# Rebalancing the one-hot row construction between the scalar and vector engines in the expert-gating stage

A Trainium2 kernel in raw Bass, reviewed for correctness before it was run.

## The reference

~~~python
import math
import jax, jax.numpy as jnp
from jax import lax
import numpy as np
D_MODEL = 1024
BATCH = 1
SEQ = 256
DEPTH = 2
EPS = 1e-6
MIX_DIM = D_MODEL
CONV_DIM = MIX_DIM // 2
CONV_GROUPS = 8
CONV_K = 3
LSTM_HEADS = 4
LSTM_DIM = MIX_DIM - CONV_DIM
LSTM_DH = LSTM_DIM // LSTM_HEADS
CHUNK = 128
OFF_XIN = 0
OFF_B = OFF_XIN + CONV_DIM
OFF_C = OFF_B + CONV_DIM
OFF_Q = OFF_C + CONV_DIM
OFF_K = OFF_Q + LSTM_DIM
OFF_V = OFF_K + LSTM_DIM
OFF_O = OFF_V + LSTM_DIM
OFF_IF = OFF_O + LSTM_DIM
IN_COLS = OFF_IF + 2 * LSTM_HEADS
N_MEM = 256
X_HEADS = 4
X_DH = D_MODEL // X_HEADS
P_HEADS = 8
N_KEYS = 128
N_EXPERTS = N_KEYS * N_KEYS
P_QDIM = 256
P_HALF = P_QDIM // 2
TOPK = 16
PEER_BLOCK = 128
kernel_name = 'hybrid_conv_mlstm_peer_block'
def rms_norm(x, g):
    xf = x.astype(jnp.float32)
    y = xf * lax.rsqrt(jnp.mean(xf * xf, axis=-1, keepdims=True) + EPS)
    return (y * g.astype(jnp.float32)).astype(x.dtype)
def mlstm_chunkwise(q, k, v, i_pre, f_pre):
    B, S, H, DH = q.shape
    NC = S // CHUNK
    f32 = jnp.float32
    def to_chunks(a):
        return a.astype(f32).reshape(B, NC, CHUNK, H, DH).transpose(1, 0, 3, 2, 4)
    def gate_chunks(a):
        return a.astype(f32).reshape(B, NC, CHUNK, H).transpose(1, 0, 3, 2)
    qc = to_chunks(q)
    kc = to_chunks(k) * (DH ** -0.5)
    vc = to_chunks(v)
    ig = gate_chunks(i_pre)
    bcum = jnp.cumsum(jax.nn.log_sigmoid(gate_chunks(f_pre)), axis=-1)
    mask = jnp.tril(jnp.ones((CHUNK, CHUNK), dtype=bool))
    def step(carry, inp):
        C, n, m = carry
        q_, k_, v_, i_, b_ = inp
        D = b_[..., :, None] - b_[..., None, :] + i_[..., None, :]
        D = jnp.where(mask, D, -jnp.inf)
        inter = b_ + m[..., None]
        m_t = jnp.maximum(inter, jnp.max(D, axis=-1))
        Dw = jnp.exp(D - m_t[..., None])
        iw = jnp.exp(inter - m_t)
        s = jnp.einsum('bhtd,bhsd->bhts', q_, k_) * Dw
        num = jnp.einsum('bhts,bhsv->bhtv', s, v_) + iw[..., None] * jnp.einsum('bhvk,bhtk->bhtv', C, q_)
        den = jnp.sum(s, axis=-1) + iw * jnp.einsum('bhtk,bhk->bht', q_, n)
        h = num / jnp.maximum(jnp.abs(den), jnp.exp(-m_t))[..., None]
        bL = b_[..., -1]
        gsum = bL[..., None] - b_ + i_
        m_new = jnp.maximum(bL + m, jnp.max(gsum, axis=-1))
        wdec = jnp.exp(bL + m - m_new)
        ws = jnp.exp(gsum - m_new[..., None])
        C_new = wdec[..., None, None] * C + jnp.einsum('bhsv,bhsk->bhvk', v_ * ws[..., None], k_)
        n_new = wdec[..., None] * n + jnp.einsum('bhs,bhsk->bhk', ws, k_)
        return (C_new, n_new, m_new), h
    init = (jnp.zeros((B, H, DH, DH), f32), jnp.zeros((B, H, DH), f32), jnp.zeros((B, H), f32))
    _, hs = lax.scan(step, init, (qc, kc, vc, ig, bcum))
    return hs.transpose(1, 0, 3, 2, 4).reshape(B, S, H, DH)
def hybrid_mixer(h, w_in, b_if, conv_w, conv_b, g_head, w_out):
    B, S, _ = h.shape
    z = h @ w_in
    xin = z[..., OFF_XIN:OFF_B]
    bg = z[..., OFF_B:OFF_C]
    cg = z[..., OFF_C:OFF_Q]
    q = z[..., OFF_Q:OFF_K].reshape(B, S, LSTM_HEADS, LSTM_DH)
    k = z[..., OFF_K:OFF_V].reshape(B, S, LSTM_HEADS, LSTM_DH)
    v = z[..., OFF_V:OFF_O].reshape(B, S, LSTM_HEADS, LSTM_DH)
    o = jax.nn.sigmoid(z[..., OFF_O:OFF_IF])
    gates = z[..., OFF_IF:] + b_if
    i_pre = gates[..., :LSTM_HEADS]
    f_pre = gates[..., LSTM_HEADS:]
    u = cg * xin
    c = lax.conv_general_dilated(u, conv_w[:, None, :], window_strides=(1,), padding=[(CONV_K - 1, 0)],
                                 dimension_numbers=('NWC', 'WIO', 'NWC'), feature_group_count=CONV_DIM)
    y_conv = bg * (c + conv_b)
    ht = mlstm_chunkwise(q, k, v, i_pre, f_pre).reshape(B, S, LSTM_DIM)
    hl = (o.astype(jnp.float32) * ht).reshape(B, S, LSTM_HEADS, LSTM_DH)
    hl = hl * lax.rsqrt(jnp.mean(hl * hl, axis=-1, keepdims=True) + EPS)
    y_lstm = (hl.reshape(B, S, LSTM_DIM) * g_head.astype(jnp.float32)).astype(h.dtype)
    return jnp.concatenate([y_conv, y_lstm], axis=-1) @ w_out
def memory_cross_attention(h, memn, w_xq, w_xk, w_xv, w_xo):
    B, S, _ = h.shape
    q = (h @ w_xq).reshape(B, S, X_HEADS, X_DH)
    k = (memn @ w_xk).reshape(B, N_MEM, X_HEADS, X_DH)
    v = (memn @ w_xv).reshape(B, N_MEM, X_HEADS, X_DH)
    s = jnp.einsum('bshd,bmhd->bhsm', q, k).astype(jnp.float32) * (X_DH ** -0.5)
    p = jax.nn.softmax(s, axis=-1).astype(h.dtype)
    out = jnp.einsum('bhsm,bmhd->bshd', p, v).reshape(B, S, D_MODEL)
    return out @ w_xo
def peer_ffn(h, w_pq, sub_keys, u_experts, v_experts):
    B, S, D = h.shape
    blocks = h.reshape(-1, PEER_BLOCK, D)
    def block(xb):
        q = (xb @ w_pq).reshape(PEER_BLOCK, P_HEADS, 2, P_HALF)
        sc = jnp.einsum('thpc,hpkc->thpk', q, sub_keys)
        sv, si = lax.top_k(sc, TOPK)
        cand = (sv[..., 0, :, None] + sv[..., 1, None, :]).reshape(PEER_BLOCK, P_HEADS, TOPK * TOPK)
        cid = (si[..., 0, :, None] * N_KEYS + si[..., 1, None, :]).reshape(PEER_BLOCK, P_HEADS, TOPK * TOPK)
        fv, fi = lax.top_k(cand, TOPK)
        eid = jnp.take_along_axis(cid, fi, axis=-1)
        g = jax.nn.softmax(fv.astype(jnp.float32), axis=-1).astype(xb.dtype)
        ue = jnp.take(u_experts, eid, axis=0)
        ve = jnp.take(v_experts, eid, axis=0)
        a = jax.nn.gelu(jnp.einsum('thkd,td->thk', ue, xb), approximate=False)
        return jnp.einsum('thk,thkd->td', g * a, ve)
    return lax.map(block, blocks).reshape(B, S, D)
def setup_inputs(seed: int = 0) -> dict:
    key = jax.random.key(seed)
    ks = jax.random.split(key, 24)
    def nrm(k, shape, scale):
        return jax.random.normal(k, shape, jnp.float32) * scale
    x = nrm(ks[0], (BATCH, SEQ, D_MODEL), 1.0)
    mem = nrm(ks[1], (BATCH, N_MEM, D_MODEL), 1.0)
    g_mix = 1.0 + nrm(ks[2], (DEPTH, D_MODEL), 0.02)
    w_in = nrm(ks[3], (DEPTH, D_MODEL, IN_COLS), D_MODEL ** -0.5)
    b_i = nrm(ks[4], (DEPTH, LSTM_HEADS), 0.1)
    b_f = 3.0 + nrm(ks[5], (DEPTH, LSTM_HEADS), 0.1)
    b_if = jnp.concatenate([b_i, b_f], axis=-1)
    conv_w = nrm(ks[6], (DEPTH, CONV_K, CONV_DIM), CONV_K ** -0.5)
    conv_b = nrm(ks[7], (DEPTH, CONV_DIM), 0.02)
    g_head = 1.0 + nrm(ks[8], (DEPTH, LSTM_DIM), 0.02)
    w_out = nrm(ks[9], (DEPTH, MIX_DIM, D_MODEL), MIX_DIM ** -0.5)
    g_xattn = 1.0 + nrm(ks[10], (DEPTH, D_MODEL), 0.02)
    g_mem = 1.0 + nrm(ks[11], (DEPTH, D_MODEL), 0.02)
    w_xq = nrm(ks[12], (DEPTH, D_MODEL, D_MODEL), D_MODEL ** -0.5)
    w_xk = nrm(ks[13], (DEPTH, D_MODEL, D_MODEL), D_MODEL ** -0.5)
    w_xv = nrm(ks[14], (DEPTH, D_MODEL, D_MODEL), D_MODEL ** -0.5)
    w_xo = nrm(ks[15], (DEPTH, D_MODEL, D_MODEL), D_MODEL ** -0.5)
    g_ffn = 1.0 + nrm(ks[16], (DEPTH, D_MODEL), 0.02)
    w_pq = nrm(ks[17], (DEPTH, D_MODEL, P_HEADS * P_QDIM), D_MODEL ** -0.5)
    sub_keys = nrm(ks[18], (DEPTH, P_HEADS, 2, N_KEYS, P_HALF), P_HALF ** -0.5)
    u_experts = nrm(ks[19], (DEPTH, N_EXPERTS, D_MODEL), D_MODEL ** -0.5)
    v_experts = nrm(ks[20], (DEPTH, N_EXPERTS, D_MODEL), 0.25)
    g_final = 1.0 + nrm(ks[21], (D_MODEL,), 0.02)
    return {'x': x, 'mem': mem, 'g_mix': g_mix, 'w_in': w_in, 'b_if': b_if, 'conv_w': conv_w,
            'conv_b': conv_b, 'g_head': g_head, 'w_out': w_out, 'g_xattn': g_xattn, 'g_mem': g_mem,
            'w_xq': w_xq, 'w_xk': w_xk, 'w_xv': w_xv, 'w_xo': w_xo, 'g_ffn': g_ffn, 'w_pq': w_pq,
            'sub_keys': sub_keys, 'u_experts': u_experts, 'v_experts': v_experts, 'g_final': g_final}
def reference(x, mem, g_mix, w_in, b_if, conv_w, conv_b, g_head, w_out, g_xattn, g_mem,
              w_xq, w_xk, w_xv, w_xo, g_ffn, w_pq, sub_keys, u_experts, v_experts, g_final):
    for l in range(DEPTH):
        h = rms_norm(x, g_mix[l])
        x = x + hybrid_mixer(h, w_in[l], b_if[l], conv_w[l], conv_b[l], g_head[l], w_out[l])
        h = rms_norm(x, g_xattn[l])
        x = x + memory_cross_attention(h, rms_norm(mem, g_mem[l]), w_xq[l], w_xk[l], w_xv[l], w_xo[l])
        h = rms_norm(x, g_ffn[l])
        x = x + peer_ffn(h, w_pq[l], sub_keys[l], u_experts[l], v_experts[l])
    return rms_norm(x, g_final)
_drawn_inputs = setup_inputs
def setup_inputs(seed=0):
    import zlib
    import numpy as np
    out = dict(_drawn_inputs(seed))
    spreads = {}
    factors = {'g_xattn': 7.31, 'g_mem': 5.779, 'g_final': 7.542, 'g_ffn': 3.146}
    for name, (base, spread) in spreads.items():
        noise = np.random.default_rng([zlib.crc32(name.encode()), seed]).standard_normal(out[name].shape)
        drawn = base * np.exp(spread * noise) if base else spread * noise
        out[name] = __import__('jax').numpy.asarray(drawn.astype(out[name].dtype))
    for name, factor in factors.items():
        out[name] = (out[name] * factor).astype(out[name].dtype)
    return out
~~~

## The kernel before

This version passed the check below.

Parts that the change does not touch are left out, as marked.

~~~python
from contextlib import ExitStack
import concourse.bass as bass
from concourse import mybir
FP32 = mybir.dt.float32
F32R = mybir.dt.float32r
U32 = mybir.dt.uint32
ALU = mybir.AluOpType
ACT = mybir.ActivationFunctionType
AX = mybir.AxisListType
ds = bass.ds
P = 128
D = 1024
KB = D // P
T = 256
TB = T // P
NMEM = 256
DEPTH = 2
EPS = 1e-6
LH = 4
LSTM_SCALE = 128 ** -0.5
XH = 4
X_SCALE = 256 ** -0.5
PH = 8
SETS = 2 * PH
TOPK = 16
NKEYS = 128
LOWEST = -3.4028234663852886e38
IN_SLABS, K_SLABS, OUT_SLABS, Q_SLABS, XV_SLABS, XO_SLABS, PQ_SLABS = 28, 8, 8, 8, 8, 8, 16
U_SLABS = V_SLABS = 128
IN_AT = 0
K1_AT = IN_AT + IN_SLABS
OUT_AT = K1_AT + K_SLABS // 2
K2_AT = OUT_AT + OUT_SLABS
Q_AT = K2_AT + K_SLABS // 2
XV_AT = Q_AT + Q_SLABS
XO_AT = XV_AT + XV_SLABS
PQ_AT = XO_AT + XO_SLABS
U_AT = PQ_AT + PQ_SLABS
V_AT = U_AT + U_SLABS
SLABS = V_AT + V_SLABS
Z_Q, Z_K, Z_V, Z_O, Z_B, Z_U, Z_C = range(0, IN_SLABS, 4)
Z_ORDER = (12, 16, 20, 24, 0, 8, 4)
RING = 4
IN_EV, K_EV = 0, IN_SLABS
Q_EV = K_EV + K_SLABS
PQ_EV = Q_EV + Q_SLABS
U_EV = PQ_EV + PQ_SLABS
ACT_EVS = U_EV + U_SLABS
DVE_EVS = OUT_SLABS + XO_SLABS
G_MIX, G_MEM, G_XATTN, G_FFN = 0, 8, 16, 24
G_HEAD, CONV_W, CONV_B, B_IF, W_IF = 32, 36, 48, 52, 60
N_PARAM = W_IF + KB * 8
USE_MIX, USE_MEM, USE_Y, USE_XATTN, USE_AO, USE_FFN, USES = range(7)
XN_INDEX = {USE_MIX: 0, USE_MEM: 1, USE_Y: 2, USE_XATTN: 3, USE_FFN: 4}
XN_USES = len(XN_INDEX)
CHUNKED = 2 * KB
NORM_MIX, NORM_MEM, NORM_XATTN, NORM_FFN, NORMS = range(5)
WHOLE = 2
KEYS_READ = 64
RETRIEVED = 88
POOL_COLS = (range(0, 2), range(2, 4), range(0, 3), range(2, 4))
ACT_COLS = (range(2, 4), range(0, 2), range(3, 4), range(0, 2))
ROWS_DVE = 3
GROUPS = T // 4
class Steps:
    def __init__(self, eng, sem):
        self.eng, self.sem, self.n = eng, sem, 0
    def mark(self, ins):
        ins.then_inc(self.sem, 1)
        self.n += 1
    def join(self):
        self.eng.wait_ge(self.sem, self.n)
    def link(self, ins):
        self.mark(ins)
        self.join()
    def restart(self):
        self.join()
        self.eng.sem_clear(self.sem)
        self.n = 0
def trunk(nc, x, mem, slabs, params, g_final, sub_keys, out):
    ctx = ExitStack()
    with ctx:
        base = (nc.sbuf_base + 63) // 64 * 64
        limit = nc.sbuf_usable_end
        ctx.enter_context(nc.sbuf_tensor("arena", [P, (limit - base - 64) // 4], FP32))
        top = [base]
        def at(name, offset, shape, dt=FP32):
            return nc.alloc_sbuf_tensor_at(name, shape, dt, offset=offset)
        def sb(name, shape, dt=FP32):
            size = 4
            for n in shape[1:]:
                size *= n
            t = at(name, top[0], shape, dt)
            top[0] += (size + 31) // 32 * 32
            assert top[0] <= limit, name
            return t
        raw = sb("raw", [P, RING, D])
        w_hi = sb("w_hi", [P, RING, KB, P], F32R)
        w_lo = sb("w_lo", [P, RING, KB, P], F32R)
        xT = sb("xT", [P, KB, T])
        act_at = top[0]
        act_hi = sb("act_hi", [P, KB, T], F32R)
        act_lo = sb("act_lo", [P, KB, T], F32R)
        hot_col = at("hot_col", act_at, [P, RING, 4, P])
        y_nat = at("y_nat", act_at, [P, 4, 512])
        hot_row = at("hot_row", act_at + RING * 4 * P * 4, [P, RING, 4, P])
        ident = sb("ident", [P, P])
        eps = sb("eps", [P, 1])
        ones = sb("ones", [P, P])
        tri = sb("tri", [P, P])
        iota = sb("iota", [P, P])
        par = sb("par", [P, N_PARAM])
        gfin = sb("gfin", [P, KB])
        wif_hi = sb("wif_hi", [P, KB, 8], F32R)
        wif_lo = sb("wif_lo", [P, KB, 8], F32R)
        rowT = sb("rowT", [P, T])
        colT = sb("colT", [P, T])
        gateT = sb("gateT", [P, T])
        ngateT = sb("ngateT", [P, T])
        cols16 = sb("cols16", [P, 4 * RING])
        gated_at = top[0]
        gated = sb("gated", [P, NKEYS, T])
        def tmp(name, kib, shape, dt=FP32):
            size = 4
            for n in shape[1:]:
                size *= n
            assert kib * 1024 + size <= NKEYS * T * 4, name
            return at(name, gated_at + int(kib * 1024), shape, dt)
        memT = tmp("memT", 0, [P, KB, NMEM])
        mem_lo = tmp("mem_lo", 0, [P, KB, NMEM], F32R)
        mem_hi = tmp("mem_hi", 120, [P, KB, NMEM], F32R)
        kT = tmp("kT", 8, [P, K_SLABS, NMEM])
        v_mem = tmp("v_mem", 24, [P, 2, D])
        zT = tmp("zT", 32, [P, IN_SLABS, T])
        u_pad = tmp("u_pad", 60, [P, 4, T + 2])
        conv = tmp("conv", 65, [P, 4, T])
        v_nat = tmp("v_nat", 69, [P, TB, LH, P])
        arg = tmp("arg", 73, [P, LH, 384])
        s_w = tmp("s_w", 79, [P, LH, 384])
        den = tmp("den", 85, [P, LH, T])
        hl = tmp("hl", 89, [P, LH, T])
        o_sig = tmp("o_sig", 93, [P, LH, T])
        gates = tmp("gates", 97, [P, TB, 8])
        nf = tmp("nf", 97.25, [P, TB, 4])
        ef = tmp("ef", 97.5, [P, TB, 4])
        ls = tmp("ls", 97.75, [P, TB, 4])
        b_nat = tmp("b_nat", 98, [P, TB, 4])
        r_nat = tmp("r_nat", 98.25, [P, TB, 4])
        mf = tmp("mf", 98.5, [P, TB, 4])
        r_row = tmp("r_row", 99, [4, T])
        m_row = tmp("m_row", 100, [4, T])
        e_row = tmp("e_row", 101, [4, T])
        rstd = tmp("rstd", 102, [P, T])
        sq = tmp("sq", 104, [P, KB, T])
        e_bc = tmp("e_bc", 104, [P, LH, T])
        xn = tmp("xn", 112, [P, KB, T])
        skT = tmp("skT", 120, [P, SETS, NKEYS])
        qT = tmp("qT", 32, [P, KB, T])
# ... lines 159 to 183 left out
        ps = ctx.enter_context(nc.psum_tensor("ps", [P, 8, 512], FP32))
        def pair(b0, n):
            return ps[:, b0:b0 + n // 2, :].rearrange("p b (i t) -> p (b i) t", i=2)
        def sem(name):
            return ctx.enter_context(nc.semaphore(name))
# ... lines 189 to 269 left out
        def _(act):
# ... lines 271 to 310 left out
            with act.Fori(0, DEPTH) as layer:
# ... lines 312 to 314 left out
                act.wait_ge(par_loaded, layer * 16 + 16)
                nc.scalar.activation(wif_hi[:].rearrange("p k c -> p (k c)"), par[:, W_IF:W_IF + KB * 8],
                                     ACT.Copy).then_inc(wif_hi_ready, 1)
                operand_hi(layer, USE_MIX)
                act.wait_ge(mem_loaded, layer * 16 + 16)
                squares(memT)
                act.wait_ge(nf_ready, layer + 1)
                step.link(nc.scalar.activation(ef[:], nf[:], ACT.Exp))
                nc.scalar.activation(ef[:], ef[:], ACT.Ln, bias=1.0).then_inc(lnf_ready, 1)
                step.restart()
                group(layer, Z_Q, copy_to(zT, Z_Q))
                roots(layer * NORMS + NORM_MEM + 1)
                group(layer, Z_K, copy_to(zT, Z_K))
                operand_hi(layer, USE_MEM, dst=mem_hi)
                act.wait_ge(eb_ready, layer + 1)
                nc.scalar.activation(e_row[:], e_row[:], ACT.Exp, scale=-1.0).then_inc(e_ready, 1)
                group(layer, Z_V, copy_to(zT, Z_V))
                act.wait_ge(bc_mm, layer + 1)
                nc.scalar.activation(e_bc[:], pair(4, 4), ACT.Copy).then_inc(e_bc_ready, 1)
                act.wait_ge(arg_ready, layer + 1)
                nc.scalar.activation(arg[:], arg[:], ACT.Exp, scale=-1.0).then_inc(dw_ready, 1)
                group(layer, Z_O, copy_to(zT, Z_O))
                act.wait_ge(v_tr, layer + 1)
                nc.scalar.activation(v_nat[:].rearrange("p b h c -> p (b h c)"),
                                     ps[:, 4:6, :].rearrange("p b c -> p (b c)"), ACT.Copy).then_inc(v_nat_ready, 1)
                act.wait_ge(act_evac, layer * ACT_EVS + Z_O + 4 + RING)
                nc.scalar.activation(o_sig[:], zT[:, Z_O:Z_O + 4, :], ACT.Sigmoid).then_inc(o_ready, 1)
                group(layer, Z_B, copy_to(zT, Z_B))
                group(layer, Z_U, copy_to(zT, Z_U))
                act.wait_ge(nd_mm, layer + 1)
                nc.scalar.activation(den[:], pair(6, 4), ACT.Abs).then_inc(abs_ready, 1)
                group(layer, Z_C, copy_to(zT, Z_C), (0, 1))
                act.wait_ge(hl_ready, layer + 1)
                nc.scalar.activation(den[:], hl[:], ACT.Square).then_inc(hsq_ready, 1)
                group(layer, Z_C, copy_to(zT, Z_C), (2, 3))
                act.wait_ge(hms_mm, layer + 1)
                nc.scalar.activation(o_sig[:], pair(6, 4), ACT.Sqrt, bias=eps[:], scale=1.0 / P).then_inc(hroot_ready, 1)
                group(layer, K1_AT, copy_to(kT), (0, 1))
                operand_hi(layer, USE_Y, K1_AT, order=(1, 0))
                group(layer, K1_AT, copy_to(kT), (2, 3))
                x_group(layer, OUT_AT, 0)
                roots(layer * NORMS + NORM_XATTN + 1)
                operand_hi(layer, USE_XATTN, K2_AT)
                group(layer, K2_AT, copy_to(kT, 4))
                section(layer, Q_AT, Q_SLABS, copy_to(qT))
                act.wait_ge(nmax_ready, layer + 1)
                for i in range(2 * XH):
                    last = nc.scalar.activation(prob[:, i, :], pair(4, 8)[:, i, :], ACT.Exp, bias=nmax[:, i:i + 1],
                                                scale=X_SCALE, accum_out=rsum[:, i:i + 1])
                last.then_inc(exp_ready, 1)
                group(layer, XV_AT)
                act.wait_ge(pt_mm, layer + 1)
                nc.scalar.activation(probT[:, 1], pair(6, 4), ACT.Copy).then_inc(pt_act, 1)
                group(layer, XV_AT + RING)
                act.wait_ge(slab_done, layer * SLABS + XO_AT)
                nc.scalar.activation(v_mem[:, 1, :], ps[:, 2:4, :].rearrange("p b c -> p (b c)"),
                                     ACT.Copy).then_inc(vmem_act, 1)
                for half in range(2):
                    act.wait_ge(xo_mm, layer * 2 + half + 1)
                    nc.scalar.activation(act_hi[:, 4 * half:4 * half + 4], pair(4 + 2 * half, 4),
                                         ACT.Copy).then_inc(act_hi_ready, 1)
                x_group(layer, XO_AT, OUT_SLABS)
                roots(layer * NORMS + NORM_FFN + 1)
                operand_hi(layer, USE_FFN, PQ_AT)
                section(layer, PQ_AT, PQ_SLABS, copy_to(qpT))
                def gelu_to(first):
                    return lambda j, n: nc.scalar.activation(gated[:, ds(n + first, 1), :], ps[:, j:j + 1, 0:T], ACT.Gelu)
                def scores_out(b, dst):
                    act.wait_ge(sc_mm, layer * TB + b + 1)
                    nc.scalar.activation(dst[:].rearrange("p n k -> p (n k)"),
                                         ps[:, 4:8, :].rearrange("p b c -> p (b c)"), ACT.Copy).then_inc(sc_evac, 1)
                scores_out(0, scores0)
                section(layer, U_AT, RING, gelu_to(0))
                scores_out(1, scores1)
                section(layer, U_AT + RING, KEYS_READ - RING, gelu_to(RING))
                act.wait_ge(keys_read, layer + 1)
                section(layer, U_AT + KEYS_READ, RING, gelu_to(KEYS_READ))
                act.wait_ge(fin_ready, layer + 1)
                nc.scalar.activation(g_exp[:], g_exp[:], ACT.Exp).then_inc(gexp_ready, 1)
                section(layer, U_AT + KEYS_READ + RING, RETRIEVED - KEYS_READ - RING, gelu_to(KEYS_READ + RING))
                act.wait_ge(ret_mm, layer + 1)
                section(layer, U_AT + RETRIEVED, U_SLABS - RETRIEVED, gelu_to(RETRIEVED))
                flat_col = hot_col[:].rearrange("p s i c -> p (s i) c")
                def gated_hi(j, n):
                    nc.scalar.activation(act_hi[:, j:j + 1, :], gated[:, n, :], ACT.Copy).then_inc(ga_hi_ready, 1)
                act.wait_ge(cols_ready, layer + 1)
                settle(act)
                with act.Fori(0, GROUPS // RING) as g:
                    for s in range(0, RING, 2):
                        act.wait_ge(gate_mm, layer * GROUPS + g * RING + s + 2)
                        settle(act)
                        for q in (s, s + 1):
                            for i in ACT_COLS[q]:
                                nc.scalar.activation(hot_col[:, q, i, :], iota[:], ACT.Abs, scale=-1.0,
                                                     bias=colT[:, ds(g * (4 * RING) + 4 * q + i, 1)])
                            for i in range(ROWS_DVE, 4):
                                last = nc.scalar.activation(hot_row[:, q, i, :], iota[:], ACT.Abs, scale=-1.0,
                                                            bias=rowT[:, ds(g * (4 * RING) + 4 * q + i, 1)])
                        step.link(last)
                        cols = flat_col[:, 4 * s + ACT_COLS[s].start:4 * (s + 1) + ACT_COLS[s + 1].stop, :]
                        nc.scalar.activation(cols, cols, ACT.Relu, scale=-1.0, bias=ones[:, 0:1])
                        for q in (s, s + 1):
                            for i in range(ROWS_DVE, 4):
                                token = ds(g * (4 * RING) + 4 * q + i, 1)
                                last = nc.scalar.activation(hot_row[:, q, i, :], hot_row[:, q, i, :], ACT.Relu,
                                                            scale=ngateT[:, token], bias=gateT[:, token])
                        last.then_inc(hot_act_ready, 2)
                    step.restart()
                act.wait_ge(gated_ready, layer + 1)
                for j in range(RING):
                    gated_hi(j, slice(j, j + 1))
                with act.Fori(0, V_SLABS // RING - 1) as g:
                    for j in range(RING):
                        act.wait_ge(slab_done, layer * SLABS + V_AT + g * RING + j + 1)
                        act.wait_ge(raw_loaded[j], (layer * (SLABS // RING) + (V_AT // RING + 2) + g) * 16)
                        nc.scalar.activation(w_hi[:, j].rearrange("p k c -> p (k c)"), raw[:, j, :],
                                             ACT.Copy).then_inc(hi_ready, 1)
                        gated_hi(j, ds(g * RING + RING + j, 1))
                for j in range(RING):
                    act.wait_ge(slab_done, layer * SLABS + SLABS - RING + j + 1)
                    act.wait_ge(raw_loaded[j], (layer + 1) * (SLABS // RING * 16) + 16)
                    nc.scalar.activation(w_hi[:, j].rearrange("p k c -> p (k c)"), raw[:, j, :],
                                         ACT.Copy).then_inc(hi_ready, 1)
                act.wait_ge(slab_done, layer * SLABS + SLABS)
                for i in range(2, 4):
                    nc.scalar.activation(y_nat[:, i, :], ps[:, i, :], ACT.Copy).then_inc(y_act_ready, 1)
            act.wait_ge(x_ffn, DEPTH + 1)
            squares(xT)
            roots(DEPTH * NORMS + 1)
        @block.vector
        def _(dve):
            step = Steps(dve, dve_step)
            def lo_part(layer, at0, g, j):
                dve.wait_ge(hi_ready, layer * SLABS + at0 + g * RING + j + 1)
                nc.vector.tensor_tensor(w_lo[:, j].rearrange("p k c -> p (k c)"), raw[:, j, :],
                                        w_hi[:, j].rearrange("p k c -> p (k c)").bitcast(FP32),
                                        ALU.subtract).then_inc(lo_ready, 1)
            def group(layer, at0, slots=range(RING)):
                for j in slots:
                    lo_part(layer, at0 + RING, 0, j)
            def x_group(layer, at0):
                for n in range(KB):
                    dve.wait_ge(slab_done, layer * SLABS + at0 + n + 1)
                    add_to_x(n % RING, n).then_inc(dve_evac, 1)
                    lo_part(layer, at0 + RING + n // RING * RING, 0, n % RING)
            def section(layer, at0, slabs_n, evac=None):
                with dve.Fori(0, slabs_n // RING) as g:
                    for j in range(RING):
                        if evac is not None:
                            dve.wait_ge(slab_done, layer * SLABS + at0 + g * RING + j + 1)
                            evac(j, g * RING + j).then_inc(dve_evac, 1)
                        lo_part(layer, at0 + RING, g, j)
            def add_to_x(j, n):
                return nc.vector.tensor_tensor(xT[:, ds(n, 1), :], xT[:, ds(n, 1), :], ps[:, j:j + 1, 0:T], ALU.add)
            def norm(src, g_col, norm_count, half_done):
                dve.wait_ge(root_ready, norm_count)
                step.link(nc.vector.reciprocal(rstd[:], rstd[:]))
                for half in range(2):
                    for k in range(4 * half, 4 * half + 4):
                        last = nc.vector.scalar_tensor_tensor(xn[:, k, :], src[:, k, :], g_col[:, k:k + 1], rstd[:],
                                                              ALU.mult, ALU.mult)
                    half_done(last)
            def operand_lo(layer, use, hi=act_hi, lo=act_lo, order=(0, 1)):
                for i, half in enumerate(order):
                    h = slice(4 * half, 4 * half + 4)
                    dve.wait_ge(act_hi_ready, layer * (2 * USES) + 2 * use + i + 1)
                    nc.vector.tensor_tensor(lo[:, h], pair(4 + 2 * half, 4) if use == USE_AO else xn[:, h],
                                            hi[:, h].bitcast(FP32), ALU.subtract).then_inc(act_ready, 1)
            def to_xn(ins):
                ins.then_inc(xn_ready, 1)
            nc.vector.sem_inc(dve_evac, RING)
            dve.wait_ge(x_loaded, 32)
            nc.vector.sem_inc(x_ffn, 1)
            for j in range(RING):
                dve.wait_ge(hi_ready, j + 1)
                nc.vector.tensor_tensor(w_lo[:, j].rearrange("p k c -> p (k c)"), raw[:, j, :],
                                        w_hi[:, j].rearrange("p k c -> p (k c)").bitcast(FP32),
                                        ALU.subtract).then_inc(lo_ready, 1)
            dve.wait_ge(consts, 4)
            with dve.Fori(0, DEPTH) as layer:
                dve.wait_ge(wif_hi_ready, layer + 1)
                nc.vector.tensor_tensor(wif_lo[:].rearrange("p k c -> p (k c)"), par[:, W_IF:W_IF + KB * 8],
                                        wif_hi[:].rearrange("p k c -> p (k c)").bitcast(FP32),
                                        ALU.subtract).then_inc(wif_ready, 1)
                norm(xT, par[:, G_MIX:G_MIX + 8], layer * NORMS + NORM_MIX + 1, to_xn)
                operand_lo(layer, USE_MIX)
                dve.wait_ge(gates_mm, layer + 1)
                step.link(nc.vector.tensor_tensor(
                    gates[:], ps[:, 4, 0:16].rearrange("p (b c) -> p b c", b=TB),
                    par[:, B_IF:B_IF + 8].unsqueeze(1).to_broadcast([P, TB, 8]), ALU.add))
                nc.vector.scalar_tensor_tensor(nf[:], gates[:, :, 4:8], -1.0, gates[:, :, 4:8], ALU.mult, ALU.min).then_inc(nf_ready, 1)
                step.mark(nc.vector.tensor_scalar(mf[:], gates[:, :, 4:8], 0.0, None, ALU.min))
                dve.wait_ge(lnf_ready, layer + 1)
                step.join()
                nc.vector.tensor_tensor(ls[:], mf[:], ef[:], ALU.subtract).then_inc(ls_ready, 1)
                group(layer, Z_Q)
                dve.wait_ge(cum_ready, layer + 1)
                step.link(nc.vector.tensor_copy(b_nat[:], ps[:, 6, 0:8].rearrange("p (b h) -> p b h", b=TB)))
# ... lines 513 to 595 left out
                operand_lo(layer, USE_FFN)
                section(layer, PQ_AT, PQ_SLABS)
                def slab(i):
                    lo_part(layer, U_AT + i - i % RING, 0, i % RING)
                def top16(first, second, beside):
                    rows = (first, second)
                    for src, _, v, _ in rows:
                        step.mark(nc.vector.max(v[:, 0:8], src))
                    slab(beside)
                    step.join()
                    for src, struck, v, i in rows:
                        nc.vector.max_index(i[:, 0:8], v[:, 0:8], src)
                        step.mark(nc.vector.match_replace(struck, v[:, 0:8], src, LOWEST))
                    slab(beside + 1)
                    step.join()
                    for _, struck, v, _ in rows:
                        step.mark(nc.vector.max(v[:, 8:16], struck))
                    step.join()
                    for _, struck, v, i in rows:
                        step.mark(nc.vector.max_index(i[:, 8:16], v[:, 8:16], struck))
                for n in range(0, TB * SETS, 2):
                    if n % SETS == 0:
                        dve.wait_ge(sc_evac, layer * TB + n // SETS + 1)
                        settle(dve)
                    src = (scores0, scores1)[n // SETS]
                    step.join()
                    top16(*[(src[:, m % SETS, :], struck[:, m - n, 0:NKEYS], top_v[:, m, :], top_u[:, m, :])
                            for m in (n, n + 1)], beside=n + RING)
                step.join()
                nc.vector.tensor_copy(top_i[:], top_u[:]).then_inc(keys_read, 1)
                for n in range(0, TB * PH, 2):
                    step.join()
                    for m in (n, n + 1):
                        step.mark(nc.vector.tensor_tensor(
                            cand[:, m - n, :].rearrange("p (a b) -> p a b", a=TOPK),
                            top_v[:, 2 * m, :].unsqueeze(2).to_broadcast([P, TOPK, TOPK]),
                            top_v[:, 2 * m + 1, :].unsqueeze(1).to_broadcast([P, TOPK, TOPK]), ALU.add))
                    slab(RING + TB * SETS + 2 * n)
                    step.join()
                    top16(*[(cand[:, m - n, :], struck[:, m - n, :], fin_v[:, m, :], fin_i[:, m, :])
                            for m in (n, n + 1)], beside=RING + TB * SETS + 2 * n + 1)
                    slab(RING + TB * SETS + 2 * n + 3)
                step.join()
                at_slab = RING + TB * SETS + 2 * TB * PH
                nc.vector.tensor_tensor(g_exp[:], fin_v[:], fin_v[:, :, 0:1].to_broadcast([P, TB * PH, TOPK]),
                                        ALU.subtract).then_inc(fin_ready, 1)
                flat_i = fin_i[:].rearrange("p c k -> p (c k)")
                step.mark(nc.vector.tensor_scalar(a_u[:], flat_i, 4, None, ALU.logical_shift_right))
                step.mark(nc.vector.tensor_scalar(b_u[:], flat_i, 15, None, ALU.bitwise_and))
                slab(at_slab)
                step.join()
                step.mark(nc.vector.tensor_copy(a_f[:], a_u[:]))
                step.mark(nc.vector.tensor_copy(b_f[:], b_u[:]))
                slab(at_slab + 1)
                keys = top_i[:].rearrange("p (c s) a -> p c s a", s=2)
                pick4 = pick[:].rearrange("p (c k) a -> p c k a", k=TOPK)
                n = at_slab + 2
                for side, (place, found) in enumerate(((a_f, row_f), (b_f, col_f))):
                    step.join()
                    step.mark(nc.vector.tensor_tensor(
                        pick[:], place[:].unsqueeze(2).to_broadcast([P, TB * PH * TOPK, TOPK]),
                        iota[:, 0:TOPK].unsqueeze(1).to_broadcast([P, TB * PH * TOPK, TOPK]), ALU.is_equal))
                    for i in range(3):
                        slab(n + i)
                    step.join()
                    step.mark(nc.vector.tensor_tensor(
                        pick4, pick4, keys[:, :, side, :].unsqueeze(2).to_broadcast([P, TB * PH, TOPK, TOPK]), ALU.mult))
                    for i in range(3, 6):
                        slab(n + i)
                    step.join()
                    step.mark(nc.vector.tensor_reduce(found[:], pick[:], AX.X, ALU.add))
                    for i in range(6, 8):
                        slab(n + i)
                    n += 8
                step.join()
                dve.wait_ge(gexp_ready, layer + 1)
                step.mark(nc.vector.tensor_reduce(g_sum[:], g_exp[:], AX.X, ALU.add))
                slab(n)
                step.join()
                step.mark(nc.vector.reciprocal(g_sum[:], g_sum[:]))
                slab(n + 1)
                step.join()
                nc.vector.tensor_tensor(g_exp[:], g_exp[:], g_sum[:].unsqueeze(2).to_broadcast([P, TB * PH, TOPK]),
                                        ALU.mult).then_inc(decoded, 1)
                assert n + 2 == RETRIEVED, n
                section(layer, U_AT + RETRIEVED - RING, RING)
                dve.wait_ge(ret_mm, layer + 1)
                step.mark(nc.vector.tensor_copy(rowT[:], ps[:, 4, 0:T]))
                step.mark(nc.vector.tensor_copy(gateT[:], ps[:, 5, 0:T]))
                step.mark(nc.vector.tensor_scalar(ngateT[:], ps[:, 5, 0:T], -1.0, None, ALU.mult))
                nc.vector.tensor_copy(colT[:], ps[:, 4, T:2 * T]).then_inc(cols_ready, 1)
                section(layer, U_AT + RETRIEVED, U_SLABS - RETRIEVED)
                step.join()
                def hot(n, s):
                    dve.wait_ge(gate_mm, layer * GROUPS + n + 1)
                    for i in range(ROWS_DVE):
                        t = n * 4 + i
                        last = nc.vector.tensor_scalar(hot_row[:, s, i, :], iota[:], rowT[:, ds(t, 1)],
                                                       gateT[:, ds(t, 1)], ALU.is_equal, ALU.mult)
                    last.then_inc(hot_row_ready, 1)
                def gate(n, s, final=False):
                    dve.wait_ge(gate_mm, layer * GROUPS + n + 1 + RING)
                    g4 = gated[:, :, ds(n * 4, 4)].rearrange("p i t -> p t i")
                    return nc.vector.tensor_tensor(g4, g4, ps[:, 4 + s, :].rearrange("p (t i) -> p t i", t=4), ALU.mult)
                dve.wait_ge(slab_done, layer * SLABS + V_AT)
                hot(0, 0)
                hot(1, 1)
                dve.wait_ge(act_evac, (layer + 1) * ACT_EVS + RING)
                settle(dve)
                with dve.Fori(0, GROUPS // RING - 1) as g:
                    for s in range(RING):
                        hot(g * RING + s + 2, (s + 2) % RING)
                        gate(g * RING + s, s)
                hot(GROUPS - 2, 2)
                gate(GROUPS - 4, 0)
                hot(GROUPS - 1, 3)
                for s in (1, 2, 3):
                    last = gate(GROUPS - 4 + s, s)
                last.then_inc(gated_ready, 1)
                def gated_lo(j, n, ready):
                    dve.wait_ge(ga_hi_ready, ready)
                    nc.vector.tensor_tensor(act_lo[:, j:j + 1, :], gated[:, n, :], act_hi[:, j:j + 1, :].bitcast(FP32),
                                            ALU.subtract).then_inc(ga_ready, 1)
                for j in range(RING):
                    gated_lo(j, slice(j, j + 1), layer * V_SLABS + j + 1)
                with dve.Fori(0, V_SLABS // RING - 1) as g:
                    for j in range(RING):
                        lo_part(layer, V_AT + RING, g, j)
                        gated_lo(j, ds(g * RING + RING + j, 1), layer * V_SLABS + g * RING + RING + j + 1)
                for j in range(RING):
                    lo_part(layer, SLABS, 0, j)
                dve.wait_ge(slab_done, layer * SLABS + SLABS)
                for i in range(2):
                    nc.vector.tensor_copy(y_nat[:, i, :], ps[:, i, :]).then_inc(y_ready, 1)
                dve.wait_ge(y_mm, layer + 1)
                for m in range(4):
                    last = nc.vector.tensor_tensor(xT[:, 2 * m:2 * m + 2, :], xT[:, 2 * m:2 * m + 2, :],
                                                   pair(4, 8)[:, 2 * m:2 * m + 2, :], ALU.add)
                last.then_inc(x_ffn, 1)
                step.restart()
            dve.wait_ge(x_ffn, DEPTH + 1)
            norm(xT, gfin[:], DEPTH * NORMS + 1, step.mark)
            step.join()
            nc.vector.sem_inc(out_ready, 1)
        @block.tensor
        def _(pe):
            PARTS = ((w_hi, act_hi), (w_lo, act_hi), (w_hi, act_lo))
            def slab_product(j, hi, lo):
                for k in range(KB):
                    for i, (w, a) in enumerate(((w_hi, hi), (w_lo, hi), (w_hi, lo))):
                        last = nc.tensor.matmul(ps[:, j, 0:T], w[:, j, k, :], a[:, k, :],
                                                start=(k == 0 and i == 0), stop=(k == KB - 1 and i == 2))
                last.then_inc(slab_done, 1)
            def project(layer, at0, slabs_n, evac, ev_at, ev_per_layer):
                settle(pe)
                with pe.Fori(0, slabs_n // RING) as g:
                    for j in range(RING):
                        pe.wait_ge(lo_ready, layer * SLABS + at0 + g * RING + j + 1)
                        pe.wait_ge(evac, layer * ev_per_layer + ev_at + g * RING + j + 1)
                        slab_product(j, act_hi, act_lo)
            def group(layer, at0, ev_at, hi=act_hi, lo=act_lo):
                for j in range(RING):
                    pe.wait_ge(lo_ready, layer * SLABS + at0 + j + 1)
                    pe.wait_ge(act_evac, layer * ACT_EVS + ev_at + j + 1)
                    slab_product(j, hi, lo)
            def mean_square(sq_count):
                pe.wait_ge(sq_ready, sq_count)
                for k in range(KB):
                    last = nc.tensor.matmul(ps[:, 7, 0:T], ones[:], sq[:, k, :], start=(k == 0), stop=(k == KB - 1))
                last.then_inc(ms_ready, 1)
            def x_group(layer, at0, ev_at):
                def chunk(k):
                    pe.wait_ge(sq_chunk, layer * CHUNKED + ev_at + k + 1)
                    return nc.tensor.matmul(ps[:, 7, 0:T], ones[:], sq[:, k, :], start=(k == 0), stop=(k == KB - 1))
                for n in range(KB):
                    pe.wait_ge(lo_ready, layer * SLABS + at0 + n + 1)
                    pe.wait_ge(dve_evac, layer * DVE_EVS + ev_at + n + 1)
                    slab_product(n % RING, act_hi, act_lo)
                    if n:
                        chunk(n - 1)
                chunk(KB - 1).then_inc(ms_ready, 1)
            def operand(layer, use):
                pe.wait_ge(act_ready, layer * (2 * USES) + 2 * use + 2)
            nc.tensor.sem_inc(gate_mm, RING)
            pe.wait_ge(consts, 4)
            with pe.Fori(0, DEPTH) as layer:
                mean_square(layer * WHOLE + 1)
                operand(layer, USE_MIX)
                pe.wait_ge(wif_ready, layer + 1)
                for b in range(TB):
                    for k in range(KB):
# ... lines 787 to 945 left out
def kernel(x, mem, g_mix, w_in, b_if, conv_w, conv_b, g_head, w_out, g_xattn, g_mem,
# ... lines 947 to 979 left out
    args = [nc.dram_tensor(name, a.shape, FP32, kind="ExternalInput").ap() for name, a in arrays.items()]
    out = nc.dram_tensor("out", (P, KB, T), FP32, kind="ExternalOutput").ap()
# ... lines 982 to 985 left out
~~~

## The change

The gating stage builds one-hot row and column tiles for four tokens per group and multiplies them into a gate map. The author moves some row work off the scalar engine by making `ROWS_DVE` a per-slot tuple. Slots 0 to 2 keep three rows on the vector engine and one on the scalar engine, while slot 3 has all four rows built on the vector engine. The scalar engine thus issues two fewer small activations per ring turn, and the ready semaphores keep their counts.

~~~diff
--- before.py
+++ after.py
@@ -59,9 +59,9 @@
 KEYS_READ = 64
 RETRIEVED = 88
 POOL_COLS = (range(0, 2), range(2, 4), range(0, 3), range(2, 4))
 ACT_COLS = (range(2, 4), range(0, 2), range(3, 4), range(0, 2))
-ROWS_DVE = 3
+ROWS_DVE = (3, 3, 3, 4)
 GROUPS = T // 4
 class Steps:
     def __init__(self, eng, sem):
         self.eng, self.sem, self.n = eng, sem, 0
@@ -406,16 +406,16 @@
                         for q in (s, s + 1):
                             for i in ACT_COLS[q]:
                                 nc.scalar.activation(hot_col[:, q, i, :], iota[:], ACT.Abs, scale=-1.0,
                                                      bias=colT[:, ds(g * (4 * RING) + 4 * q + i, 1)])
-                            for i in range(ROWS_DVE, 4):
+                            for i in range(ROWS_DVE[q], 4):
                                 last = nc.scalar.activation(hot_row[:, q, i, :], iota[:], ACT.Abs, scale=-1.0,
                                                             bias=rowT[:, ds(g * (4 * RING) + 4 * q + i, 1)])
                         step.link(last)
                         cols = flat_col[:, 4 * s + ACT_COLS[s].start:4 * (s + 1) + ACT_COLS[s + 1].stop, :]
                         nc.scalar.activation(cols, cols, ACT.Relu, scale=-1.0, bias=ones[:, 0:1])
                         for q in (s, s + 1):
-                            for i in range(ROWS_DVE, 4):
+                            for i in range(ROWS_DVE[q], 4):
                                 token = ds(g * (4 * RING) + 4 * q + i, 1)
                                 last = nc.scalar.activation(hot_row[:, q, i, :], hot_row[:, q, i, :], ACT.Relu,
                                                             scale=ngateT[:, token], bias=gateT[:, token])
                         last.then_inc(hot_act_ready, 2)
@@ -687,9 +687,9 @@
                 section(layer, U_AT + RETRIEVED, U_SLABS - RETRIEVED)
                 step.join()
                 def hot(n, s):
                     dve.wait_ge(gate_mm, layer * GROUPS + n + 1)
-                    for i in range(ROWS_DVE):
+                    for i in range(ROWS_DVE[s]):
                         t = n * 4 + i
                         last = nc.vector.tensor_scalar(hot_row[:, s, i, :], iota[:], rowT[:, ds(t, 1)],
                                                        gateT[:, ds(t, 1)], ALU.is_equal, ALU.mult)
                     last.then_inc(hot_row_ready, 1)
~~~

## The check

The check is the build for the chip, then a run in the instruction-level simulator with its race detector on. The run must end, and the outputs must be finite and agree with the reference within bounds. The ways it can end:

A. it passes
B. a data race: two accesses to the same memory (SBUF, PSUM or DRAM) that nothing orders, a PSUM bank conflict among them
C. a semaphore race: a wait that different increments can meet, or an increment or clear that is not ordered with a wait and can change what the wait sees
D. deadlock or hang: instructions wait on each other for ever, whether the build finds the cycle, the simulator stops, or the run times out
E. NaN or inf turns up in an output or on the way
F. wrong values: finite, but they differ from the reference by more than the check allows
G. a read of memory that was never written or still holds another tile's data, or an access out of bounds
H. the build refuses the kernel: no space, an operand or instruction that the hardware rules do not allow, or a check of the builder such as low-precision accumulation
I. the chip stops the program with an error

## The review, before the run

The change touches `hot_row`, `hot_col`, the scalar engine's `step` chain, and `hot_act_ready` and `hot_row_ready`.

**Scalar step chain, the riskiest part.** The body runs for `s` in 0 and 2, each time over `q in (s, s + 1)`. First come the Abs passes into `hot_col` and `hot_row`. Then `step.link(last)` increments on `last` and waits, and then an in-place Relu runs over `cols`. `last` is assigned only in the row loops, so the link covers all Abs passes only if a row activation is the final one issued.

- Trip `s = 0`: q=0 issues cols 2,3 and row 3. q=1 issues cols 0,1 and row 3. `last` is the row of q=1, the final Abs. `cols` is `flat_col[:, 2:6]`. This is safe.
- Trip `s = 2`: q=2 issues col 3 and row 3, and `last` is that row. q=3 then issues cols 0 and 1 (`ACT_COLS[3]` is `range(0, 2)`). Its row loop is now `range(4, 4)`, which is empty, so `last` stays at q=2's row. The increment sits two instructions before the end of the Abs group.
- The Relu's slice is `4*2+3 : 4*3+2`, that is 11:14. Indices 12 and 13 are `hot_col[:, 3, 0]` and `hot_col[:, 3, 1]`, exactly the two writes after the marked instruction.

`join` therefore passes while those two Abs activations may still be in flight. The Relu reads and overwrites their outputs with no semaphore between them. Before the change, q=3's row 3 followed them and carried the mark.

Program order on the engine does not close this. The kernel waits for its own engine's writes elsewhere: `step.link(... ACT.Exp)` precedes the in-place Ln, and `act.wait_ge(act_evac, ...)` precedes the Sigmoid of `zT`, which this engine filled. The Trainium skill's VectorE page reports stale same-engine read-after-write without a semaphore, including a ScalarE accumulator output used as the next operand. The pattern occurs on all 16 trips in both layers, so the detector will meet it on the first trip.

**`hot_act_ready`.** In the second phase of `s = 2`, `last` is reassigned to q=2's row Relu. It is issued after the column Relu, so its +2 covers both slots' scalar work. The total stays 4 per trip and 64 per layer. `last` is never undefined, since q=2 always has a row. Safe.

**Row Relu in place.** q=2's row 3 Abs is the marked instruction, so its Relu is ordered. Safe.

**`hot_row` slot 3, row 3.** The scalar engine no longer writes it. `hot(n, 3)` writes it after `dve.wait_ge(gate_mm, layer * GROUPS + n + 1)`. `gate_mm` is seeded with `RING`, so group n-4 has finished reading the slot. `last` in `hot` is the fourth row, so `hot_row_ready` still rises once per group after all vector rows. Safe.

**Scalar operands.** `rowT` and `gateT` are written on the vector engine with `step.mark`, and `step.join()` precedes `hot`. Safe.

**Aliasing.** `hot_row` occupies the 8 KiB of `act_lo`. The wait on `slab_done` for `V_AT` precedes the first `hot`, and the extra row stays inside slot 3. Safe.

**Indexing.** `s` is a Python integer at every `hot` call, including `(s + 2) % RING`, 2 and 3. The tuple index is valid.

**Numerics.** The vector path computes equality times gate. The scalar path computes relu(gate - gate*|iota - row|). For integer indices and positive softmax gates both give the same one-hot row.

**Clear and deadlock.** `step.restart()` joins on every counted mark before the clear. No count changed for any cross-engine wait, so a hang or a semaphore race is unlikely.

**Least trusted place:** `step.link(last)` in the `s = 2` trip, followed by the Relu over `cols`.

Chances: A 5%, B 90%, C 1%, D 1%, E 0.5%, F 1%, G 0.5%, H 0.5%, I 0.5%.

Forecast: B

## The result

The version failed with a data race.

~~~text
RaceCondition: Single-core race (core 0)
READ(hot_col_55) without proper synchronization with prior op WRITE(hot_col_55) which is Activation instruction #474, but this READ is only synchronized with Activation instructions through #473.
Prior Instruction I-1425 : ACT Activation out=[dt.float32@hot_col_55_set+1536:[[2048, 128], [1, 128]]] in=[dt.float32@iota_62_set:[[128, 128], [1, 128]], dt.float32@colT_68_set:R[Activation_tmp_1423][[256, 128], [1, 1]], -1, 0] func=ActivationFunctionType.Abs 
Current Instruction I-1434 : ACT Activation wait:S[act_step]>=2 out=[dt.float32@hot_col_55_set+1408:[[2048, 128], [1, 384]]] in=[dt.float32@hot_col_55_set+1408:[[2048, 128], [1, 384]], dt.float32@ones_60_set:[[128, 128], [1, 1]], -1, 0] func=ActivationFunctionType.Relu 
  Fil
~~~

## The repair

A later version passed the same check. Against the failing version:

~~~diff
--- before.py
+++ after.py
@@ -399,26 +399,26 @@
                     nc.scalar.activation(act_hi[:, j:j + 1, :], gated[:, n, :], ACT.Copy).then_inc(ga_hi_ready, 1)
                 act.wait_ge(cols_ready, layer + 1)
                 settle(act)
                 with act.Fori(0, GROUPS // RING) as g:
                     for s in range(0, RING, 2):
                         act.wait_ge(gate_mm, layer * GROUPS + g * RING + s + 2)
                         settle(act)
                         for q in (s, s + 1):
                             for i in ACT_COLS[q]:
-                                nc.scalar.activation(hot_col[:, q, i, :], iota[:], ACT.Abs, scale=-1.0,
-                                                     bias=colT[:, ds(g * (4 * RING) + 4 * q + i, 1)])
+                                last = nc.scalar.activation(hot_col[:, q, i, :], iota[:], ACT.Abs, scale=-1.0,
+                                                            bias=colT[:, ds(g * (4 * RING) + 4 * q + i, 1)])
                             for i in range(ROWS_DVE[q], 4):
                                 last = nc.scalar.activation(hot_row[:, q, i, :], iota[:], ACT.Abs, scale=-1.0,
                                                             bias=rowT[:, ds(g * (4 * RING) + 4 * q + i, 1)])
                         step.link(last)
                         cols = flat_col[:, 4 * s + ACT_COLS[s].start:4 * (s + 1) + ACT_COLS[s + 1].stop, :]
-                        nc.scalar.activation(cols, cols, ACT.Relu, scale=-1.0, bias=ones[:, 0:1])
+                        last = nc.scalar.activation(cols, cols, ACT.Relu, scale=-1.0, bias=ones[:, 0:1])
                         for q in (s, s + 1):
                             for i in range(ROWS_DVE[q], 4):
                                 token = ds(g * (4 * RING) + 4 * q + i, 1)
                                 last = nc.scalar.activation(hot_row[:, q, i, :], hot_row[:, q, i, :], ACT.Relu,
                                                             scale=ngateT[:, token], bias=gateT[:, token])
                         last.then_inc(hot_act_ready, 2)
                     step.restart()
                 act.wait_ge(gated_ready, layer + 1)
                 for j in range(RING):
~~~

## Which parts matter

Each of these was run through the same check:

- only the part of the repair at lines 408 to 409 (from `nc.scalar.activation(hot_col[:, q, i, :], iota[:], ACT.Abs, scale=-1.0`) of the failing version: passed the check
- only the part of the repair at lines 415 to 415 (from `nc.scalar.activation(cols, cols, ACT.Relu, scale=-1.0, bias=ones[:, 0:`) of the failing version: failed with a data race, as before

## Why

**The fault.** In the scalar engine's ring loop, the Abs pass and the in-place column Relu are separated only by `step.link(last)`. `link` attaches an increment to `last` and then waits for it. In the failing version's Abs pass `last` is assigned only in the row loop, `for i in range(ROWS_DVE[q], 4)`. The column Abs activations are issued without being assigned to anything.

While `ROWS_DVE` was 3, every slot had one scalar row, issued after its columns. The row of the second slot was therefore always the final Abs of the trip. With `(3, 3, 3, 4)`, slot 3's row loop is `range(4, 4)` and issues nothing.

In the trip `s = 2` the Abs pass runs in this order:

1. `hot_col[:, 2, 3]`
2. `hot_row[:, 2, 3]`, where `last` stays
3. `hot_col[:, 3, 0]`
4. `hot_col[:, 3, 1]`

The mark lands on item 2, and the wait covers nothing after it.

**How the message follows.** A partition of `hot_col` holds 16 tiles of 128 elements. The Relu's slice is `flat_col[:, 11:14]`, which starts at 11 × 128 = 1408 and covers 384 elements. The message prints exactly that, `hot_col_55_set+1408` with `[1, 384]`.

The prior write starts at 1536 = 12 × 128, which is `hot_col[:, 3, 0]`. The message says the read is synchronized through #473 and that the write is #474. This fits the marked row Abs being #473 and the unmarked column Abs following directly.

The wait `S[act_step]>=2` is the second link of the loop body. The count is 1 after `s = 0` and 2 after `s = 2`, and `step.restart()` sets it back to zero each turn. `hot_col[:, 3, 1]`, at 13 × 128 = 1664, is equally uncovered, but the printed message names only the write at 1536.

Trip `s = 0` is unaffected. Slot 1 still issues a scalar row after its columns, so its mark is on the final Abs.

**The repair.** Assigning `last` in the column loop (lines 408 to 409) puts the mark on the Abs that is truly issued last: `hot_col[:, 3, 1]` in `s = 2`, and slot 1's row in `s = 0`. That part alone passed the check. It cures the fault, because the Relu now waits for a completion that follows every Abs it reads.

Line 415, `last = nc.scalar.activation(cols, cols, ACT.Relu, ...)`, has nothing to do with this failure. Alone it failed with the same race, because it acts after the link. With the present tuple it does not alter which instruction carries `hot_act_ready` either. Slot 2 always has one scalar row, whose Relu reassigns `last` before `last.then_inc(hot_act_ready, 2)`.

Line 415 would matter if both slots of a pair had no scalar row. Then, with lines 408 to 409 in place, `last` would still be an Abs when `hot_act_ready` is attached. That case was not run.

Giving the four-row slot to slot 2 instead of slot 3 would also leave a row as the final Abs of the trip (not run).

**Not settled.** The message does not say in which turn or layer the race was met. It also does not show whether the simulated values were wrong, and no comparison of values is printed.

## On a chip

Possibly: the Trainium skill's VectorE page reports stale same-engine reads without a semaphore, but its one ScalarE case is an accumulator output used as the next operation's scale, not a tensor output read back as here. If the Relu did read old bytes of `hot_col`, the one-hot column of token 0 or token 1 in slot 3, or both, could be wrong with nothing in the code shown to report it. Nothing shown settles whether that happens.

## The review in hindsight

The forecast and the cause were both right. The deciding step was to ask which instruction `last` names when a loop is empty, instead of only comparing counts: "Its row loop is now `range(4, 4)`, which is empty, so `last` stays at q=2's row." The review then worked out the Relu's slice as 11:14 and matched 12 and 13 to the two writes after the mark. The message's offsets 1408 and 1536 are tiles 11 and 12 of that arithmetic.

The review also noted that `last` is reassigned to q=2's row Relu before `hot_act_ready` is attached. That is why the part of the repair at line 415 made no difference when run alone.

One step was supported less firmly than it reads. The measurement cited against relying on program order concerns VectorE reads and a ScalarE accumulator output, not this exact pattern. The kernel's own habit of linking before in-place work was the closer evidence.

## What to carry to other kernels

When a loop bound becomes a per-slot value, find every loop that can now run zero times and ask what a variable such as `last` holds after the empty loop. A semaphore mark covers at most the work up to the instruction that carries it, so check that no writer of anything the next operation reads is issued after that instruction, even on the same engine. Unchanged increment and wait counts prove nothing about this: here every count stayed the same and the mark merely sat two instructions too early.
